# A change to a kernel

A Trainium2 kernel in raw Bass. Each change is traced through the code before it is run; then its result is given, and at the end why.

## The inputs

From the reference program:

~~~python
D_MODEL = 1024
BATCH = 1
SEQ = 1024
DEPTH = 2
DEC_BATCH = 8
DEC_SEQ = 4
PAST_LEN = 256
PAGE_SIZE = 128
N_A_LAYERS = DEPTH // 2
N_B_LAYERS = DEPTH - N_A_LAYERS
D_RNN = D_MODEL
N_RG_BLOCKS = 8
RG_BLOCK = D_RNN // N_RG_BLOCKS
RG_CONV_W = 4
RG_C = 8.0
HEAD_DIM = 64
N_HEADS = D_MODEL // (2 * HEAD_DIM)
D_K = N_HEADS * 2 * HEAD_DIM
D_V = N_HEADS * 2 * HEAD_DIM
ATTN_SCALE = HEAD_DIM ** -0.5
D_FF = 3 * D_MODEL
FFN_CONV_W = 3
N_BUCKETS = 32
MAX_DISTANCE = 128
Q_BLOCK = 128
EPS = 1e-6
NEG_INF = -1e30
kernel_name = 'yoco_rglru_diffattn_step'
~~~

The reference program's inputs, by name, type and shape:

~~~text
x_prompt: float32 [1, 1024, 1024]
x_sample: float32 [8, 4, 1024]
state_rglru_h: float32 [1, 8, 1024]
state_rglru_conv: float32 [1, 8, 3, 1024]
state_ffn_conv: float32 [2, 8, 2, 6144]
cache_k: float32 [20, 128, 8, 2, 64]
cache_v: float32 [20, 128, 8, 128]
page_table: int32 [8, 2]
rel_bias: float32 [32, 8]
norm_mix: float32 [2, 1024]
norm_ffn: float32 [2, 1024]
final_norm: float32 [1024]
rg_w_in: float32 [1, 1024, 2048]
rg_conv_w: float32 [1, 4, 1024]
rg_conv_b: float32 [1, 1024]
rg_w_a: float32 [1, 8, 128, 128]
rg_b_a: float32 [1, 1024]
rg_w_x: float32 [1, 8, 128, 128]
rg_b_x: float32 [1, 1024]
rg_lambda: float32 [1, 1024]
rg_w_out: float32 [1, 1024, 1024]
kv_norm: float32 [1024]
w_kv: float32 [1024, 2048]
attn_w_q: float32 [1, 1024, 1024]
lam_q1: float32 [1, 64]
lam_k1: float32 [1, 64]
lam_q2: float32 [1, 64]
lam_k2: float32 [1, 64]
attn_subln: float32 [1, 128]
attn_w_o: float32 [1, 1024, 1024]
ffn_w_up: float32 [2, 1024, 6144]
ffn_conv_w: float32 [2, 3, 6144]
ffn_conv_b: float32 [2, 6144]
ffn_w_down: float32 [2, 3072, 1024]
~~~

## The kernel

This version passes the check below. Parts that the changes do not touch are left out, as marked.

~~~python
from contextlib import ExitStack
import numpy as np
import concourse.bass as bass
from concourse import mybir
P = 128
D = 1024
KT = D // P
SEQ = 1024
NB, NS = 8, 4
TS = NB * NS
T = SEQ + TS
NCH = 3
CH = T // NCH
# ... lines 14 to 18 left out
HD = 64
DFF = 3072
FT = DFF // P
GROUPS = FT // 2
RW = 4
FW = 3
# ... lines 25 to 168 left out
C_RGB = C_RGW + RW * KT
# ... lines 170 to 179 left out
QUARTERS = 4
# ... lines 181 to 236 left out
BANK, TURN = places()
FINAL = 5 * KT
FLO = (0, 400, 800)
FW_ = (400, 400, 256)
def final_cols(c):
    return slice(FLO[c], FLO[c] + FW_[c])
def root_cols(c):
    return slice(FLO[c] // QUARTERS, (FLO[c] + FW_[c]) // QUARTERS)
# ... lines 245 to 248 left out
def program(nc, I, O, S):
# ... lines 250 to 252 left out
    with ExitStack() as ctx:
        top = [(nc.sbuf_base + 63) // 64 * 64]
        def at(name, shape, dt, offset):
            assert offset + 4 * int(np.prod(shape[1:])) <= nc.sbuf_usable_end, name
            return nc.alloc_sbuf_tensor_at(name, shape, dt, offset=offset)
# ... lines 258 to 274 left out
        COL = sb("columns", [P, NCOL])
        ONES = sb("ones", [P, P])
        IDENT = sb("ident", [P, P])
        PICK = sb("first_rows", [P, P])
        EPSC = sb("eps", [P, 1])
        CARRY = sb("carriers", [P, 15])
        HBA = sb("half_b_a", [P, KT])
        HBX = sb("half_b_x", [P, KT])
        SP2 = sb("softplus_twice", [P, KT])
        SPM = sb("softplus_minus_4", [P, KT])
        SPT = sb("softplus_tmp", [P, 4, KT])
        NLAM = sb("neg_lambda", [P, 4])
        SUBG = sb("subln_scaled", [P, 1])
# ... lines 288 to 295 left out
        RINV = sb("inverse_rms", [P, T])
        l0 = top[0]
        LINEW = 1088
        Z = [sb(f"line{i}", [P, LINEW]) for i in range(7)]
        sb("behind_lines", [P, 192])
        c0 = top[0]
        XC1 = sb("xc1", [P, LINEW])
# ... lines 303 to 320 left out
        CONVT = at("conv_tmp", [P, LINEW], F32,
                   n0 - 4 * LINEW)
# ... lines 323 to 326 left out
        def region(lo, hi):
            o = [lo]
            def place(name, shape, dt=F32):
                t = at(name, shape, dt, o[0])
                o[0] += (4 * int(np.prod(shape[1:])) + 31) // 32 * 32
# ... lines 332 to 337 stand in the diff
        W2LO = [wr(f"last_w_lo{s}", [P, KT, P], F32R) for s in range(2)]
        er = region(l0 + 7 * 4 * LINEW, f0)
        tiles_at = [region(h1, n0)] * 6 + [region(l0, l0 + 2 * 4 * LINEW)] * 6 + [er] * 12
        SHI, SLO = {}, {}
        for n, (j, s, low) in enumerate((j, s, low) for s in (1, 2, 3) for j in range(4) for low in range(2)):
            (SLO if low else SHI)[s, j] = tiles_at[n](f"s{s}_{'lo' if low else 'hi'}{j}", [P, CH], F32R)
# ... lines 344 to 349 left out
        zr, cr, fr = region(l0, c0), region(c0, c1), region(g0, end)
        RT = at("roots_by_third", [P, CH], F32, l0 + 5 * 4 * LINEW)
        RQ = at("roots_by_quarter", [P, QT + TS], F32, l0 + 3 * 4 * LINEW)
        QHI, QLO, KHI, KLO = ([] for _ in range(4))
        for p, place in enumerate((xr, yr)):
            for name, hi, lo in (("q", QHI, QLO), ("k", KHI, KLO)):
                hi.append(place(f"{name}_high{p}", [P, SEQ], F32R))
                lo.append(place(f"{name}_low{p}", [P, SEQ], F32R))
        KC = xr("k_pages", [P, NB * NPG, PAGE])
        VC = xr("v_pages", [P, NB * NPG, P])
        KS = xr("k_sample", [P, TS])
# ... lines 361 to 373 left out
        SMK = cr("sample_mask", [P, TS + 2])
        OQ = fr("o_q", [P, 2, 8, P])
        OSM = fr("o_sample", [P, NH, TS])
        OSQ = fr("o_sample_sq", [P, NH, TS])
        SW = fr("sample_w_t", [P, NPG, TS])
        SWN = fr("sample_w_new_t", [P, TS])
        SOUT = fr("sample_out", [P, SBB, P])
        SC1 = fr("sample_c1", [P, NPG, TS])
        SCN = fr("sample_c1_new", [TS, TS])
# ... lines 383 to 387 left out
        PS = ctx.enter_context(nc.psum_tensor("psum", [P, 8, 512], F32))
# ... lines 389 to 396 left out
        sq_done, sum_done, sum_mm, root_done = (
            sem(n) for n in ("sq_done", "sum_done", "sum_mm", "root_done"))
# ... lines 399 to 405 left out
        line_mm, line_read, row_out, line_out = (
            sem(n) for n in ("line_mm", "line_read", "row_out", "line_out"))
# ... lines 408 to 411 left out
        FULL = dict(u_state=2 * FT, u_used=2 * FT, tap_done=2 * FT, vc_ready=FT, gc_ready=FT, gg_ready=FT, hf_ready=FT,
                    hh_ready=FT, hl_ready=FT, tail_out=16, op_hi=len(OP), op_lo=LOWS["op_lo"], dve_lo=LOWS["dve_lo"], mm=len(STEP),
# ... lines 414 to 421 left out
            def at(self, name, n):
                return FSEMS[name], n + self.l * FULL[name]
# ... lines 424 to 443 left out
        pick_set, quarter_ready, spread_mm, spread_read = (
            sem(n) for n in ("pick_set", "quarter_ready", "spread_mm", "spread_read"))
        third_ready, third_mm, third_read = (
            sem(n) for n in ("third_ready", "third_mm", "third_read"))
# ... lines 448 to 460 left out
        def as_acc(line):
            return line.rearrange("p (c t) -> p c t", c=NCH)
# ... lines 463 to 517 left out
                wait_half(eng, l, op)
        def first_third(line):
            return line[:, FW - 1:FW - 1 + CH]
        def h_hi(f):
# ... lines 522 to 527 stand in the diff
            eng.wait_ge(ev_done, EV[e] + 1)
        def wait_event_read(eng, *e):
            eng.wait_ge(ev_free[BANK[e]], TURN[e] + 1)
        def wait_weights_read(eng, g):
# ... lines 532 to 550 left out
        def _(sp):
# ... lines 552 to 554 left out
            def pairs(lo, hi):
                for u in range(lo, hi):
# ... lines 557 to 612 left out
            def sample_bias(h):
                for r in range(NS):
                    off = REL0 - PAST - r
                    sp.dma_start(SBI[r:P:NS, TS:SCOLS + NS],
# ... lines 617 to 671 left out
            for c, lo in ((c, lo) for c in range(NCH) for lo in range(0, KT, 2)):
# ... lines 673 to 675 left out
                sp.dma_start(O["y"][:, lo:hi, cols], X[:, lo:hi, cols]).then_inc(y_out, 16)
            sp.wait_ge(y_out, 16 * NCH * KT // 2)
# ... lines 678 to 682 left out
        def _(pool):
            pool.memset(ONES[:, :], 1.0).then_inc(pool_const, 1)
            pool.memset(EPSC[:, :], EPS).then_inc(pool_const, 1)
# ... lines 686 to 742 left out
            def split_scaled(n):
                u = U_A + n
                s = u % 2
                if n < 2:
                    pool.wait_ge(*FS[0].at("mm", max(SLOTS_END[2 * n:2 * n + 2])))
# ... lines 748 to 762 left out
            def low_qk(n):
                h, k = divmod(n, 3)
                hi, lo = ((QHI, QLO), (KHI, KLO))[k]
                pool.wait_ge(qkh_done, 2 * h + k + 1)
                pool.tensor_tensor(lo[h % 2][:, :], RAW[n % 2][:, 0:SEQ], hi[h % 2][:, :].bitcast(F32),
# ... lines 768 to 786 left out
        def _(pe):
            def product(s, k, a, hi, lo, start, stop, whi=WHI, wlo=WLO):
                for c in range(NCH):
                    for w, r, first, final in ((whi, hi, True, False), (wlo, hi, False, False),
                                               (whi, lo, False, True)):
# ... lines 792 to 795 left out
            def unit(u, a, lows=None, release=False):
                pe.wait_ge(w_lo, whole(u))
                wait_room(pe, a)
                if lows is None and not release:
                    s = u % 2
                    for c in range(NCH):
                        cols = slice(c * CH, (c + 1) * CH)
# ... lines 803 to 809 left out
                for k in range(KT):
                    if lows is not None:
                        pe.wait_ge(nlo_done, lows + k + 1)
                    last = product(u % 2, k, a, XNH[:, k, :], XNL[:, k, :], k == 0, k == KT - 1)
                    if release and k < KT - 1:
# ... lines 815 to 830 stand in the diff
                pe.wait_ge(dve_const, 1)
                for c in range(2):
                    last = pe.matmul(PS[0:NH, 6 + c, :], TAB[:, :], HOT[:, c * 512:(c + 1) * 512],
                                     start=True, stop=True)
# ... lines 835 to 844 left out
            def first(j, ks):
                for k in ks:
                    for w, r in ((WHI, XNH), (WLO, XNH), (WHI, XNL)):
# ... lines 848 to 854 left out
                        for c in range(NCH):
# ... lines 856 to 867 left out
            norm_sum(0)
# ... lines 869 to 898 left out
            def ffn(l, norm, a_end):
                q = FS[l]
                def block(z, op, k, hi, lo, start):
# ... lines 902 to 904 left out
                    return pe.matmul(out, op_hi(op)[:, k, :], lo, start=False, stop=True, skip_group_check=True)
                def ready(op):
                    wait_low(pe, l, op)
                def straight(f, val):
                    if f:
                        pe.wait_ge(*q.at("k_read", 2 * f - 1 + val))
                    for k in range(KT):
# ... lines 912 to 915 left out
                        if k % 4 == 3:
                            last.then_inc(q["mm"], 1)
                def part(z, op, hi, lo, start):
                    ready(op)
                    for k in range(4):
                        last = block(z, op, k, hi[k], lo[k], start and k == 0)
                    last.then_inc(q["mm"], 1)
# ... lines 923 to 929 left out
                        pe.wait_ge(*q.at("s_lo", S_AT[3, s]))
                def pair(f):
                    a = up_banks(f)
# ... lines 933 to 939 stand in the diff
                            pe.wait_ge(*q.at("a_read", 2))
                        else:
                            pe.wait_ge(*q.at("x_read", outs_before(f)))
# ... lines 943 to 976 left out
                def first_pair():
                    wait_read(pe, a_end - 2)
                    def tiles(val, half, thirds):
                        op = (("b12", "b22") if val else ("b11", "b21"))[half], 0
                        ready(op)
                        for k in range(4 * half, 4 * half + 4):
                            if not val:
                                pe.wait_ge(*q.at("xl", k + 1))
                            for c in thirds:
                                cols = slice(c * CH, (c + 1) * CH)
                                last = block((2, 5, 7)[c] if val else (0, 1, 6)[c], op, k % 4, XNH[:, k, cols],
                                             XNL[:, k, cols], k == 0)
                        return last
# ... lines 990 to 999 stand in the diff
                        pe.wait_ge(*q.at(what, n))
                def down(g, outs, pair_before):
                    for o in outs:
# ... lines 1003 to 1017 left out
                        for c in range(NCH):
# ... lines 1019 to 1025 left out
                        last.then_inc(q["mm"], 1)
# ... lines 1027 to 1042 left out
            for k in range(KT):
                last = product((U_A + 1) % 2, k, A_A + 1, XNH[:, k, :], XNL[:, k, :], k == 0,
                               k == KT - 1)
                if k == 6:
                    pe.wait_ge(root_done, 4)
                    pe.wait_ge(sum_done, (KT - 1) * 3)
                    for c in range(NCH):
                        sums = pe.matmul(PS[32 * c:32 * (c + 1), 6, 0:CH], ONES[:, 0:32],
                                         Z[2][:, c * CH:(c + 1) * CH], start=True, stop=True)
                    sums.then_inc(sum_mm, 1)
# ... lines 1053 to 1059 stand in the diff
                    last = pe.matmul(PS[:, (6, 7, 2)[c], 0:CH], PICK[rows, :], RT[rows, :],
                                     start=True, stop=True)
                last.then_inc(third_mm, 1)
            pos = [0]
            def fill(n):
                for j in range(pos[0], min(pos[0] + n, PRODUCTS)):
                    q, k = divmod(j, KT)
                    m, c = divmod(q, NCH)
# ... lines 1068 to 1075 left out
                    s, cols = (U_A + m) % 2, slice(c * CH, (c + 1) * CH)
# ... lines 1077 to 1089 left out
            def scores(g):
# ... lines 1091 to 1101 left out
                for b in range(0, n, 512):
                    w = min(512, n - b)
                    for j, (q, k) in enumerate(((QHI, KHI), (QLO, KHI), (QHI, KLO))):
                        for c in range(2):
                            rows = slice(c * HD, (c + 1) * HD)
                            last = pe.matmul(PS[:, 2 + 2 * c + b // 512, 0:w],
                                             q[p][rows, i * P:(i + 1) * P], k[p][rows, b:b + w],
# ... lines 1109 to 1139 left out
            def sample_scores(h):
# ... lines 1141 to 1144 left out
                for bb in range(SBB):
                    for j in range(SG):
                        b = SG * bb + j
                        pe.matmul(PS[32 * j:32 * (j + 1), z, 0:TS], QP[:, 32 * b:32 * (b + 1)], KS[:, :],
                                  start=(bb == 0), stop=(bb == SBB - 1))
                for bb in range(SBB):
                    for j in range(SG):
                        b = SG * bb + j
                        last = pe.matmul(PS[32 * j:32 * (j + 1), z, TS:SCOLS],
# ... lines 1154 to 1157 left out
            def sample_weights(h):
                z = open_event("weights", h)
                pe.transpose(PS[0:TS, z, 3 * P:4 * P], RAW[(3 * h + 2) % 2][:, SEQ:T], IDENT[:, :])
                pe.wait_ge(spn_done, h + 1)
                pe.transpose(PS[0:TS, z, 0:P], SPR[:, 0:TS], IDENT[:, :])
                for g in range(NPG):
                    last = pe.transpose(PS[:, z, (g + 1) * P:(g + 2) * P],
                                        SPR[:, TS + g * P:TS + (g + 1) * P], IDENT[:, :])
# ... lines 1166 to 1191 left out
            def project(k, j, chunks):
# ... lines 1193 to 1195 left out
                for c in chunks:
                    cols = slice(c * CH, (c + 1) * CH)
# ... lines 1198 to 1203 left out
                                     start=False, stop=(k == KT - 1))
                if k == KT - 1:
                    last.then_inc(acc_done, 1)
# ... lines 1207 to 1213 stand in the diff
                if g >= 2:
                    turn_weights(g - 2)
                if g >= 3:
# ... lines 1217 to 1236 left out
            pe.matmul(PS[:, z, 0:NH * TS], ONES[:, :], OSQ[:, :, :].rearrange("p h t -> p (h t)"),
# ... lines 1238 to 1253 left out
            project(6, 0, range(NCH))
# ... lines 1255 to 1258 left out
            project(7, 0, range(NCH))
            for k in range(6, NH):
                project(k, 1, range(NCH))
# ... lines 1262 to 1292 left out
            def final_sums(c, z, line, first, end):
                n = FW_[c] // QUARTERS
                for j in range(QUARTERS):
                    lo = FLO[c] + n * j
                    last = pe.matmul(PS[32 * j:32 * (j + 1), z, 0:n], ONES[:, 0:32],
                                     line[:, lo:lo + n], start=first, stop=end)
                if end:
                    last.then_inc(fin_mm, 1)
            def final_spread(c, z):
                pe.wait_ge(fin_inv, c + 1)
                pe.wait_ge(picks_set, 1 + QUARTERS)
                n = FW_[c] // QUARTERS
                for j in range(QUARTERS):
# ... lines 1306 to 1308 left out
            pe.wait_ge(root_done, 8)
# ... lines 1310 to 1330 left out
        def _(act):
            step = Steps(act, act_step)
            def square(r, k):
                if k >= 2:
                    act.wait_ge(sum_done, (KT - 1) * r + max(1, k - 2))
                act.activation(squares(r, k), X[:, k, :], ACT.Square).then_inc(sq_done, 1)
            def high(gain, k):
# ... lines 1338 to 1344 stand in the diff
                act.activation(RINV[:, SEQ:T], PS[:, y, lo:lo + TS], ACT.Sqrt, bias=EPSC[:, :],
                               scale=1.0 / D).then_inc(root_done, 1)
            def norm_after_units(l, r, a0, gain, released):
                q = FS[l]
                def base(j):
                    act.activation(STMP[j][:, 0], X[:, j, CH:2 * CH], ACT.Copy, scale=col(gain + j)
                                   ).then_inc(q["s_base"], 1)
                def s_high(j, s):
                    act.wait_ge(*q.at("s_sum", 4 * j + s))
                    out = SHI[s, j] if s == 4 else SHI[s, j][:, :]
                    act.activation(out, STMP[j][:, s % 4], ACT.Copy).then_inc(q["s_hi"], 1)
                def row_high(k):
                    act.activation(XNH[:, k, :], X[:, k, :], ACT.Copy, scale=col(gain + k)).then_inc(q["xh"], 1)
# ... lines 1358 to 1376 left out
                row_high(KT - 1)
                act.activation(CARRY[:, 11 + 2 * l:12 + 2 * l], EPSC[:, :], ACT.Sqrt)
                for op in (("b12", 0), ("b22", 0)):
# ... lines 1380 to 1392 stand in the diff
                if OP[op] == EARLY:
                    act.wait_ge(*FS[l].at("op_lo", EARLY))
                act.activation(op_hi(op) if out is None else out, op_src(op), ACT.Copy).then_inc(FS[l]["op_hi"], 1)
            def top(l, op):
                if l and op[:2] == ("d", GROUPS - 1):
                    act.wait_ge(*FS[l].at("mm", STEP["p4", FT - 1] + 1))
                    wait_src(act, l, op)
                    weights_top(l, op, last_hi(op[2]))
                else:
                    act.wait_ge(*FS[l].at("mm", SLOT[op][1]))
                    wait_src(act, l, op)
                    weights_top(l, op)
            def copied(l, f, step):
                act.wait_ge(*FS[l].at("mm", STEP[step, f] + 1))
                z = up_banks(f) + (step == "p5")
                to = {"p1": Z[2][:, 0:CH], "p5": Z[4][:, FW - 1 + CH:FW - 1 + 2 * CH], "p6": Z[4][:, FW - 1:FW - 1 + CH]}
                act.activation(to[step], PS[:, z, 0:CH], ACT.Copy).then_inc(FS[l]["copied"], 1)
            act.wait_ge(pool_const, 4)
            act.activation(CARRY[:, 10:11], EPSC[:, :], ACT.Copy)
            def raw(n):
                act.wait_ge(sum_done, KT - 1)
                wait_acc(act, acc_rec(n))
                act.activation(as_acc((Z[1], Z[3])[n][:, 0:T]), acc(acc_rec(n)), ACT.Copy
                               ).then_inc(acc_free[acc_rec(n) % 2], 1)
            def bias_line():
                act.wait_ge(line_mm, 1)
                act.activation(BLN[:, 0:SEQ].rearrange("h (c n) -> h c n", c=2), PS[0:NH, 6:8, :],
                               ACT.Copy, scale=-1.0).then_inc(line_read, 1)
                act.wait_ge(line_read, 1)
                act.wait_ge(dve_const, 3)
                act.dma_start(S["row"], BLN[:, :]).then_inc(row_out, 16)
            def weights_high(u):
# ... lines 1425 to 1430 left out
                act.activation(WHI[:, s], WRAW[:, s], ACT.Copy).then_inc(w_hi, 1)
# ... lines 1432 to 1439 left out
            act.activation(SPT[:, 1], SPT[:, 0], ACT.Exp, scale=-1.0).then_inc(act_const, 1)
            root(0)
# ... lines 1442 to 1447 left out
            def tap(n):
                act.wait_ge(rec_used, n + 1)
                act.activation(samples(Z[4], RW - 1)[:, :, 0:RW - 1], RST[:, n], ACT.Copy
# ... lines 1451 to 1457 left out
                act.activation(taps_line(n)[:, 0:m], Z[4][:, 0:m], ACT.Identity, scale=col(C_RGW + n),
                               bias=col(C_RGB + n)).then_inc(rec_tap, 1)
            def xc_high(n):
# ... lines 1461 to 1463 left out
                act.activation(XCH[:, :], XCS[n % 2][:, 0:T], ACT.Copy).then_inc(xch_ready, 1)
# ... lines 1465 to 1468 left out
            def tanh_a(n):
# ... lines 1470 to 1474 left out
                act.activation(as_acc(Z[6][:, 0:T]), acc(acc_diag(n)), ACT.Tanh, scale=0.5,
                               bias=HBA[:, n:n + 1]).then_inc(acc_free[acc_diag(n) % 2], 1)
            def tanh_x(n):
                wait_acc(act, acc_diag(n) + 1)
                act.wait_ge(h_done, n + 1)
                act.activation(as_acc(Z[1][:, 0:T]), acc(acc_diag(n) + 1), ACT.Tanh, scale=0.5,
                               bias=HBX[:, n:n + 1]).then_inc(acc_free[(acc_diag(n) + 1) % 2], 1)
            def decay(n):
                wait_read(act, acc_diag(n))
                act.activation(Z[2][:, 0:T], Z[6][:, 0:T], ACT.Tanh, scale=SP2[:, n:n + 1],
                               bias=SP2[:, n:n + 1]).then_inc(s_ready, 1)
                act.activation(Z[3][:, 0:T], Z[6][:, 0:T], ACT.Exp, scale=SPM[:, n:n + 1],
                               bias=SPM[:, n:n + 1]).then_inc(exp_ready, 1)
            def decay_root(n):
                act.wait_ge(s_ready, n + 1)
                act.activation(Z[2][:, 0:T], Z[2][:, 0:T], ACT.Sqrt).then_inc(sqrt_ready, 1)
# ... lines 1491 to 1493 left out
            def y_high(k):
                act.wait_ge(y_done, k + 1)
                act.wait_ge(xn_free, k + 1) if k < KT - 1 else wait_acc(act, acc_gate(KT - 1))
                act.activation(XNH[:, k, :], Y[:, k, :], ACT.Copy).then_inc(nhi_done, 1)
# ... lines 1498 to 1549 left out
            def ffn(l):
                q = FS[l]
                m = SEQ + NB * (FW - 1 + NS)
                def state(f, v):
                    if f:
                        act.wait_ge(*q.at("u_used", 2 * f - 1 + v))
                    act.activation(samples(Z[4 + v], FW - 1)[:, :, 0:FW - 1], FST[:, v * FT + f], ACT.Copy
                                   ).then_inc(q["u_state"], 1)
                def tap(f, v):
# ... lines 1559 to 1563 left out
                    act.activation((Z[6], Z[3])[v][:, 0:m], Z[4 + v][:, 0:m], ACT.Identity,
                                   scale=col(w), bias=col(w + FW * 2 * FT)).then_inc(q["tap_done"], 1)
# ... lines 1566 to 1568 left out
                def high_h(f):
                    act.wait_ge(*q.at("hf_ready", f + 1))
                    if f == FT - 1:
                        act.wait_ge(*q.at("mm", STEP["p4", f] + 1))
                    elif f >= 3:
                        act.wait_ge(*q.at("mm", STEP["d", (f - 3) // 2, KT - 1] + 1))
                    act.activation(h_hi(f), Z[2][:, 0:T], ACT.Copy).then_inc(q["hh_ready"], 1)
# ... lines 1576 to 1634 left out
            for k in range(KT):
                act.wait_ge(*FS[0].at("x_read", KT * (GROUPS - 1) + k + 1))
                act.activation(XNH[:, k, :], X[:, k, :], ACT.Copy).then_inc(nhi_done, 1)
            act.dma_start(S["x"], X[:, :, :]).then_inc(x_out, 16)
            for k in range(KT):
                square(2, k)
            wait_acc(act, A_A)
            act.activation(as_acc(RAW[0][:, :]), acc(A_A), ACT.Copy).then_inc(acc_free[A_A % 2], 1)
# ... lines 1643 to 1649 stand in the diff
                h, k = divmod(n, 3)
                wait_raw(act, n)
                if h >= 2:
# ... lines 1653 to 1655 left out
                act.activation((QHI, KHI)[k][h % 2][:, :], RAW[n % 2][:, 0:SEQ], ACT.Copy
                               ).then_inc(qkh_done, 1)
            def sample_queries(h):
# ... lines 1659 to 1662 left out
                for c in range(2):
                    q = slice(c * HD, (c + 1) * HD)
                    for bb in range(SBB):
                        o = bb * (P + NS) + 8 * c
                        new = RAW[3 * h % 2][q, SEQ + bb * SG * NS:SEQ + (bb + 1) * SG * NS]
                        last = act.activation(
                            QP[q, o:o + P].rearrange("p (j y) -> p j y", j=SG)[:, :, 0:NS],
                            new.rearrange("p (j s) -> p j s", j=SG), ACT.Copy)
                last.then_inc(qs_done, 1)
            def keys_out(h):
# ... lines 1673 to 1676 left out
                act.activation(KS[:, :], RAW[n % 2][:, SEQ:T], ACT.Copy).then_inc(ks_done, 1)
            def values_out(h):
# ... lines 1679 to 1681 left out
                for half in range(2):
                    wait_event(act, "v", h, half)
                    act.activation(V[h % 2][:, 4 * half:4 * half + 4, :].rearrange("p t e -> p (t e)"),
                                   PS[:, bank(("v", h, half)), :], ACT.Copy
                                   ).then_inc(ev_free[BANK["v", h, half]], 1)
            def weights_back(g):
# ... lines 1688 to 1690 left out
                for half in range(halves(g)):
                    e = ("w", g, half)
                    wait_event(act, *e)
                    lo, hi = 512 * half, min(n, 512 * half + 512)
                    act.activation(WTS[g % 2][:, lo:hi], PS[:, bank(e), 0:hi - lo], ACT.Copy
                                   ).then_inc(ev_free[BANK[e]], 1)
            def exponentials(g):
                h, i = g // 8, tile_of(g)
                for c in range(2):
                    act.wait_ge(ttr_done, 2 * g + c + 1)
                    pr = PR[c][g % (4 - 2 * c)][:, 0:(i + 1) * P]
                    act.activation(pr, pr, ACT.Exp, scale=-1.0, bias=MX[:, g % 4, c:c + 1],
# ... lines 1703 to 1710 left out
            def deviation(h):
                act.wait_ge(var_done, h + 1)
                act.activation(SM[:, 2], SM[:, 1], ACT.Sqrt, scale=1.0 / P).then_inc(std_done, 1)
            def output_back(h, half):
# ... lines 1715 to 1718 left out
                act.activation(OTB[half][:, :], PS[:, bank(e), :], ACT.Copy,
                               scale=SUBG[:, :]).then_inc(ev_free[BANK[e]], 1)
# ... lines 1721 to 1723 left out
            def output_high(h, half):
                e = ("ot", h, half)
                wait_event(act, *e)
                act.activation(XNH[:, h, 512 * half:512 * (half + 1)], PS[:, bank(e), :], ACT.Copy,
                               scale=SUBG[:, :]).then_inc(nhi_done if half else oth_done, 1)
            def sample_exponentials(h):
                wait_event_read(act, "scores", h)
                act.activation(SPR[:, :], SPR[:, :], ACT.Exp, scale=-1.0, bias=SST[:, 0:1],
                               accum_out=SST[:, 1:2]).then_inc(sexp_done, 1)
            def sample_second(h):
# ... lines 1734 to 1737 left out
                for g in range(NPG + 1):
                    rows = TS if g == 0 else P
                    out = SCN[:, :] if g == 0 else SC1[:, g - 1, :]
                    act.activation(out.rearrange("p (j r) -> p j r", j=SG),
                                   PS[0:rows, bank(e), g * P:(g + 1) * P].rearrange(
# ... lines 1743 to 1750 left out
            def sample_back(h):
# ... lines 1752 to 1755 left out
                act.activation(SOUT[:, :, :].rearrange("p b e -> p (b e)"), PS[:, bank(e), 0:SBB * P],
                               ACT.Copy).then_inc(ev_free[BANK[e]], 1)
# ... lines 1758 to 1807 left out
            act.activation(OSQ[:, :, :].rearrange("p h t -> p (h t)"),
                           PS[:, bank(("squares",)), 0:NH * TS], ACT.Sqrt,
                           scale=1.0 / P, bias=EPSC[:, :]).then_inc(ev_free[BANK["squares",]], 1)
            weights_back(STEPS - 1)
            act.wait_ge(son_done, 1)
            act.activation(XNH[:, :, SEQ:T], OSM[:, :, :], ACT.Copy, scale=SUBG[:, :]
# ... lines 1814 to 1830 left out
            def final_root(c, z):
                act.wait_ge(fin_mm, c + 1)
                act.activation(RQ[:, root_cols(c)], PS[:, z, 0:FW_[c] // QUARTERS], ACT.Sqrt,
                               bias=EPSC[:, :], scale=1.0 / D).then_inc(fin_root, 1)
            act.activation(CARRY[:, 9:10], EPSC[:, :], ACT.Sqrt)
            for c in range(NCH):
# ... lines 1837 to 1844 left out
        def _(dve):
            step = Steps(dve, dve_step)
            MUL, ADD, SUB = ALU.mult, ALU.add, ALU.subtract
            def conv_first(src, tmp, taps, bias, hist):
                n = SEQ + NB * (hist + NS)
                if bias is not None:
                    step(dve.tensor_scalar(tmp[:, 0:n], src[:, 0:n], taps[0], bias, MUL, ADD))
# ... lines 1852 to 1861 left out
            def evac_line(a, line, hist, i=None, m=0):
# ... lines 1863 to 1865 left out
                dve.tensor_tensor(line[:, hist:hist + c2].rearrange("p (c t) -> p c t", c=2),
                                  PS[:, b:b + 2, 0:CH],
                                  RINV[:, 0:c2].rearrange("p (c t) -> p c t", c=2), MUL)
                dve.tensor_tensor(line[:, hist + c2:hist + SEQ], PS[:, b + 2, 0:left],
                                  RINV[:, c2:SEQ], MUL)
                dve.tensor_tensor(samples(line, hist)[:, :, hist:hist + NS],
                                  PS[:, b + 2, left:CH].rearrange("p (b s) -> p b s", b=NB),
                                  RINV[:, SEQ:T].rearrange("p (b s) -> p b s", b=NB), MUL
                                  ).then_inc(acc_free[a % 2], 1)
            def evac(a, line, i=None, m=0):
                wait_acc(dve, a, i, m)
                dve.tensor_tensor(as_acc(line), acc(a), as_acc(RINV[:, :]), MUL
                                  ).then_inc(acc_free[a % 2], 1)
            def add_square(r, k):
                if k:
                    dve.wait_ge(sq_done, KT * r + k + 1)
                    if k > 1:
                        dve.wait_ge(sum_done, (KT - 1) * r + k - 1)
                    dve.tensor_tensor(Z[2][:, 0:T], squares(r, 0) if k == 1 else Z[2][:, 0:T],
                                      squares(r, k), ADD).then_inc(sum_done, 1)
            def low(m, gain, k):
# ... lines 1887 to 1892 stand in the diff
            def low_plain(done, k):
                dve.wait_ge(nhi_done, done + k + 1)
                dve.tensor_tensor(XNL[:, k, :], X[:, k, :], XNH[:, k, :].bitcast(F32), SUB
                                  ).then_inc(nlo_done, 1)
# ... lines 1897 to 1905 left out
            dve.memset(PICK[:, :], 0.0).then_inc(pick_set, 1)
            dve.wait_ge(pick_set, 1)
            for j in range(QUARTERS):
                dve.memset(PICK[32 * j:32 * j + 1, :], 1.0).then_inc(pick_set, 1)
# ... lines 1910 to 1931 left out
            step(dve.reciprocal(TT, TT))
# ... lines 1933 to 1935 left out
            inverse(0)
# ... lines 1937 to 1950 left out
            def scaled_line(n):
                src = (TI, A_)[n]
                wait_read(dve, acc_rec(n))
                dve.tensor_tensor(REC[:, RW - 1:RW - 1 + SEQ], src[:, 0:SEQ], RINV[:, 0:SEQ], MUL)
                dve.tensor_tensor(samples(REC, RW - 1)[:, :, RW - 1:RW - 1 + NS],
                                  src[:, SEQ:T].rearrange("p (b s) -> p b s", b=NB),
                                  RINV[:, SEQ:T].rearrange("p (b s) -> p b s", b=NB), MUL
# ... lines 1958 to 2102 left out
            def norm_after_units(l, r, a0, gain):
# ... lines 2104 to 2115 left out
                def s_low(j, s):
                    dve.wait_ge(*q.at("s_hi", S_AT[j, s]))
                    hi, lo = (SHI[s, j], SLO[s, j]) if s == 4 else (SHI[s, j][:, :], SLO[s, j][:, :])
                    dve.tensor_tensor(lo, STMP[j][:, s % 4], hi.bitcast(F32), SUB).then_inc(q["s_lo"], 1)
# ... lines 2120 to 2139 left out
                    row_low(k)
                add_to_x(a0 + KT - 1, KT - 1)
                for s in (1, 2, 3):
                    s_low(2, s)
# ... lines 2144 to 2149 stand in the diff
                if l == 0:
# ... lines 2151 to 2157 stand in the diff
                c, o = final_piece(n)
                x = X[:, o, final_cols(c)]
                dve.wait_ge(fin_done, n + 1)
                dve.tensor_tensor(x, PS[:, n % 6, 0:FW_[c]], x, ADD).then_inc(fin_read, 1)
            def x_add(l, g, o):
                dve.wait_ge(*FS[l].at("mm", STEP["d", g, o] + 1))
# ... lines 2164 to 2166 left out
            def ffn(l, s_low):
                q = FS[l]
                h0, left = FW - 1, SEQ - 2 * CH
                def plain_third(f, v):
                    line = Z[4 + v]
                    dve.wait_ge(*q.at("mm", STEP[("k1b" if v else "k2b") if f else ("g2" if v else "v2"), f] + 1))
# ... lines 2173 to 2175 left out
                    dve.tensor_tensor(line[:, h0 + 2 * CH:h0 + SEQ], PS[:, z, 0:left], RINV[:, 2 * CH:SEQ], MUL)
                    dve.tensor_tensor(samples(line, h0)[:, :, h0:h0 + NS],
                                      PS[:, z, left:CH].rearrange("p (b s) -> p b s", b=NB),
                                      RINV[:, SEQ:T].rearrange("p (b s) -> p b s", b=NB), MUL
                                      ).then_inc(q["k_read"], 1)
                def gate_first(f):
                    line = Z[5][:, h0:h0 + CH]
                    dve.wait_ge(*q.at("copied", copies(f, "p1")))
                    dve.wait_ge(*q.at("mm", STEP["p2", f] + 1))
# ... lines 2185 to 2187 left out
                    step(dve.tensor_tensor(line, line, RINV[:, 0:CH], MUL))
                def value_first(f):
                    line = Z[4][:, h0:h0 + CH]
                    dve.wait_ge(*q.at("copied", copies(f, "p6")))
                    dve.wait_ge(*q.at("mm", STEP["p3", f] + 1))
                    dve.tensor_tensor(line, line, PS[:, up_banks(f) + 1, 0:CH], ADD).then_inc(q["b_read"], 1)
                def value_second(f):
                    line = Z[4][:, h0 + CH:h0 + 2 * CH]
                    dve.wait_ge(*q.at("copied", copies(f, "p5")))
                    dve.wait_ge(*q.at("mm", STEP["p7", f] + 1))
                    dve.tensor_tensor(line, line, PS[:, up_banks(f), 0:CH], ADD).then_inc(q["a_read"], 1)
                def value_scaled(f):
# ... lines 2200 to 2202 left out
                    step(dve.tensor_tensor(both, both, RINV[:, 0:2 * CH], MUL))
                def gate_second(f):
                    dve.wait_ge(*q.at("mm", STEP["p4", f] + 1))
                    dve.tensor_tensor(Z[5][:, h0 + CH:h0 + 2 * CH], PS[:, up_banks(f), 0:CH], RINV[:, CH:2 * CH],
                                      MUL).then_inc(q["a_read"], 1)
                def first_thirds(v, banks, read):
                    dve.wait_ge(*q.at("mm", STEP["g2" if v else "v2", 0] + 1))
                    for c in range(2):
                        dve.tensor_tensor(Z[4 + v][:, h0 + c * CH:h0 + (c + 1) * CH], PS[:, banks[c], 0:CH],
                                          RINV[:, c * CH:(c + 1) * CH], MUL).then_inc(q[read[c]], 1)
# ... lines 2213 to 2322 left out
            dve.memset(VS[:, :], 0.0).then_inc(q_zero, 1)
            dve.memset(SWN[:, :], 0.0).then_inc(q_zero, 1)
            dve.wait_ge(mask_in, 16)
            step(dve.scalar_tensor_tensor(CROW[:, :], SMK[:, TS + 1:TS + 2], NLAM[:, 3:4],
# ... lines 2327 to 2335 stand in the diff
            evac(A_A + 1, RAW[1][:, :])
            def low_first(n):
                hi, lo = ((QHI, QLO), (KHI, KLO))[n]
                dve.wait_ge(qkh_done, n + 1)
                dve.tensor_tensor(lo[0][:, :], RAW[n][:, 0:SEQ], hi[0][:, :].bitcast(F32), SUB
# ... lines 2341 to 2354 left out
            def evac_chunks(upto):
                for q in range(taken[0], upto):
                    m, c = divmod(q, NCH)
                    n = m + 2
                    cols = slice(c * CH, (c + 1) * CH)
# ... lines 2360 to 2362 left out
                    if n % 3 == 0:
                        dve.scalar_tensor_tensor(RAW[n % 2][:, cols], PS[:, chunk_bank(q), 0:CH], -HD ** -0.5,
                                                 RINV[:, cols], MUL, MUL).then_inc(raw_done, 1)
                    else:
                        dve.tensor_tensor(RAW[n % 2][:, cols], PS[:, chunk_bank(q), 0:CH], RINV[:, cols], MUL
# ... lines 2368 to 2396 left out
            def combine(g):
# ... lines 2398 to 2402 left out
                step(dve.reciprocal(SM[:, 3, 0:1], SSUM[:, h % 2, 1, i:i + 1]))
# ... lines 2404 to 2415 left out
            def scaled(h):
                dve.wait_ge(std_done, h + 1)
                step(dve.reciprocal(SM[:, 2], SM[:, 2]))
# ... lines 2419 to 2421 left out
            def sample_biases(h):
                dve.wait_ge(sb_in, 16 * NS * (h + 1))
                dve.tensor_tensor(SBI[:, 0:TS].rearrange("p (b s) -> p b s", b=NB),
                                  SBI[:, SCOLS:SCOLS + NS].unsqueeze(1).to_broadcast([P, NB, NS]),
                                  SMK[:, 0:TS].rearrange("p (b s) -> p b s", b=NB), ADD
# ... lines 2427 to 2546 left out
            def final_inverse(c):
                dve.wait_ge(fin_root, c + 1)
                dve.reciprocal(RQ[:, root_cols(c)], RQ[:, root_cols(c)]).then_inc(fin_inv, 1)
# ... lines 2550 to 2622 left out
def kernel(x_prompt, x_sample, state_rglru_h, state_rglru_conv, state_ffn_conv, cache_k, cache_v,
# ... lines 2624 to 2643 left out
    columns = cols(
        f["norm_mix"][0], f["norm_ffn"][0], f["kv_norm"], f["norm_mix"][1], f["norm_ffn"][1],
        f["final_norm"], *f["rg_conv_w"][0], f["rg_conv_b"][0], f["rg_b_a"][0], f["rg_b_x"][0],
        f["rg_lambda"][0], f["attn_subln"][0], *f["ffn_conv_w"][0], f["ffn_conv_b"][0],
        *f["ffn_conv_w"][1], f["ffn_conv_b"][1])
# ... lines 2649 to 2668 left out
    I = {k: nc.dram_tensor(f"in_{k}", v.shape, dt.from_np(v.dtype), kind="ExternalInput").ap()
         for k, v in inputs.items()}
    O = {k: nc.dram_tensor(f"out_{k}", s, dt.float32, kind="ExternalOutput").ap()
         for k, s in _OUTPUTS.items()}
    S = {k: nc.dram_tensor(f"scratch_{k}", s, dt.float32, kind="Internal").ap()
         for k, s in {"x": (P, KT, T), "row": (NH, LINE), "line": (NH, P * LINE),
                       "o": (P, NH, SEQ)}.items()}
# ... lines 2676 to 2678 left out
    def rows(a):
# ... lines 2680 to 2690 left out
~~~

## The check

Each version is built for the chip and then run in the instruction-level simulator with its race detector on. The run must end, and the outputs must be finite and agree with the reference within bounds. A version can fail by a data race, a semaphore race, a deadlock, NaN or inf, wrong values, a read of memory that it has not written, or a refusal by the build. The simulator fills memory that was never written with NaN and refuses most reads of bytes that still belong to an earlier tile. The race detector takes semaphore waits and drains, with what follows from them, as order. Queue order serves between TensorE's matmuls and transposes, except in the row-tile case below; on another engine it does not order a compute instruction's write after an earlier compute instruction's read, whatever the distance. It also counts as data races, when nothing orders them, two engines on one PSUM bank and 32-partition quadrant, reads included; two matmuls from different row tiles of one tiling mode into one bank and quadrant; and two Pool instructions in which different Q7 cores both read or both write the same 16 partitions, the cores being counted from each operand's start partition. A wait on an engine's compute instruction covers its earlier compute instructions. Most reads of SBUF or PSUM bytes last written under another tensor's name are refused, padding included.

## Change 1, to the kernel above

~~~diff
--- before.py
+++ after.py
@@ -332,6 +332,7 @@
                 assert o[0] <= hi, name
                 return t
             return place
+        SROOT = at("roots_in_sum_line", [P, CH], F32, l0 + 2 * 4 * LINEW)
         PICKS = at("first_rows_apart", [P, QUARTERS, P], F32, l0 + 4 * 4 * LINEW)
         wr = region(n0, n1)
         W2HI = [wr(f"last_w_hi{s}", [P, KT, P], F32R) for s in range(2)]
@@ -522,6 +523,12 @@
             return XNH[:, KT - 1, :] if f == FT - 1 else HHI[:, f % 3, :]
         def h_lo(f):
             return XNL[:, KT - 1, :] if f == FT - 1 else HLO[:, f % 3, :]
+        def spreads(r):
+            return 3 if r == 1 else 7
+        def spread_pieces():
+            b = SEQ - 2 * CH >> 1
+            return [(0, PS[:, 3, 0:CH], 0, CH), (1, PS[:, 4, 0:CH], 0, CH), (2, PS[:, 3, CH:CH + b], 0, b),
+                    (2, PS[:, 4, CH:CH + b], b, b), (2, PS[:, 0, CH:CH + TS], 2 * b, TS)]
         def squares(r, k):
             return Z[(3, 6)[k % 2] if r % 2 else k % 2][:, 0:T]
         def wait_event(eng, *e):
@@ -815,16 +822,32 @@
                         last.then_inc(xn_free, 1)
                 last.then_inc(acc_done, 1)
             def norm_sum(r):
-                z, y, lo = (6, 2, CH) if r == 0 else (3, 5, CH)
-                if r:
-                    pe.wait_ge(root_done, 2 * r)
-                if r == 1:
-                    pe.wait_ge(line_read, 1)
+                z, y, lo = 6, 2, CH
                 pe.wait_ge(sum_done, (KT - 1) * (r + 1))
                 pe.matmul(PS[:, z, :], ONES[:, :], Z[2][:, 0:512], start=True, stop=True)
                 pe.matmul(PS[:, z + 1, :], ONES[:, :], Z[2][:, 512:SEQ], start=True, stop=True)
                 pe.matmul(PS[:, y, lo:lo + TS], ONES[:, :], Z[2][:, SEQ:T], start=True, stop=True
                           ).then_inc(sum_mm, 1)
+            def norm_thirds(r):
+                pe.wait_ge(root_done, 2 * r)
+                if r == 1:
+                    pe.wait_ge(line_read, 1)
+                pe.wait_ge(sum_done, (KT - 1) * (r + 1))
+                for c in range(NCH):
+                    last = pe.matmul(PS[32 * c:32 * (c + 1), 3, 0:CH], ONES[:, 0:32],
+                                     Z[2][:, c * CH:(c + 1) * CH], start=True, stop=True)
+                last.then_inc(sum_mm, 1)
+            def norm_spread(r):
+                pe.wait_ge(pick_set, 1 + QUARTERS)
+                pe.wait_ge(third_ready, r)
+                for i, (c, out, lo, n) in enumerate(spread_pieces()):
+                    if i == 2:
+                        pe.wait_ge(third_mm, spreads(r) - 1)
+                    rows = slice(32 * c, 32 * (c + 1))
+                    last = pe.matmul(out, PICK[rows, :], SROOT[rows, lo:lo + n], start=True, stop=True)
+                    if i < 2:
+                        last.then_inc(third_mm, 1)
+                last.then_inc(third_mm, 1)
             def bias_line():
                 pe.wait_ge(root_done, 2)
                 pe.wait_ge(tab_in, 32)
@@ -933,7 +956,7 @@
                     b, c = a + 1, a + 2
                     def p1():
                         if f == 1:
-                            pe.wait_ge(root_done, 2 * norm + 2)
+                            pe.wait_ge(third_read, 2 * norm)
                         elif half_down(f - 1):
                             pe.wait_ge(*q.at("x_read", outs_before(f) - 1))
                         elif f == 2:
@@ -990,10 +1013,9 @@
                     tiles(0, 0, range(NCH)).then_inc(q["mm"], 1)
                     tiles(0, 1, range(NCH)).then_inc(q["mm"], 1)
                     wait_read(pe, a_end - 1)
-                    norm_sum(norm)
-                    tiles(1, 0, (0, 2))
-                    pe.wait_ge(root_done, 2 * norm + 2)
-                    tiles(1, 0, (1,)).then_inc(q["mm"], 1)
+                    norm_thirds(norm)
+                    tiles(1, 0, range(NCH)).then_inc(q["mm"], 1)
+                    norm_spread(norm)
                     tiles(1, 1, range(NCH)).then_inc(q["mm"], 1)
                 def free_of_pair(f):
                     for what, n in (("a_read", 2 * f + 2), ("b_read", f + 1), ("c_read", f + 1)):
@@ -1053,7 +1075,7 @@
             last.then_inc(acc_done, 1)
             def spread_roots():
                 pe.wait_ge(pick_set, 1 + QUARTERS)
-                pe.wait_ge(third_ready, 1)
+                pe.wait_ge(third_ready, 2)
                 wait_read(pe, A_A)
                 for c in range(NCH):
                     rows = slice(32 * c, 32 * (c + 1))
@@ -1207,7 +1229,7 @@
             fill(KT)
             spread_roots()
             fill(LEAD - KT)
-            pe.wait_ge(third_read, 2)
+            pe.wait_ge(third_read, 4)
             for g in range(STEPS):
                 h, t = divmod(g, 8)
                 scores(g)
@@ -1338,7 +1360,12 @@
                 act.activation(XNH[:, k, :], X[:, k, :], ACT.Copy, scale=col(gain + k)
                                ).then_inc(nhi_done, 1)
             def root(r):
-                z, y, lo = (6, 2, CH) if r == 0 else (3, 5, CH)
+                if r:
+                    act.wait_ge(sum_mm, r + 1)
+                    act.activation(SROOT[0:32 * NCH, :], PS[0:32 * NCH, 3, 0:CH], ACT.Sqrt,
+                                   bias=EPSC[0:32 * NCH, :], scale=1.0 / D).then_inc(root_done, 2)
+                    return
+                z, y, lo = 6, 2, CH
                 act.wait_ge(sum_mm, r + 1)
                 act.activation(RINV[:, 0:SEQ].rearrange("p (b t) -> p b t", b=2), PS[:, z:z + 2, :],
                                ACT.Sqrt, bias=EPSC[:, :], scale=1.0 / D).then_inc(root_done, 1)
@@ -1380,13 +1407,19 @@
                     act.wait_ge(acc_done, a0 + KT)
                     wait_src(act, l, op)
                     weights_top(l, op)
+                root(r)
                 for s in (2, 1, 3):
                     s_high(3, s)
                 top(l, ("b11", 1))
                 top(l, ("b21", 1))
-                root(r)
                 act.activation(CARRY[:, 12 + 2 * l:13 + 2 * l], EPSC[:, :], ACT.Gelu_apprx_tanh)
                 act.wait_ge(*q.at("mm", STEP["v1", 0] + 1))
+                act.wait_ge(third_mm, spreads(r))
+                act.activation(RINV[:, 0:2 * CH].rearrange("p (c t) -> p c t", c=2), PS[:, 3:5, 0:CH], ACT.Copy
+                               ).then_inc(third_read, 1)
+                act.activation(RINV[:, 2 * CH:SEQ].rearrange("p (c t) -> p c t", c=2),
+                               PS[:, 3:5, CH:CH + (SEQ - 2 * CH) // 2], ACT.Copy)
+                act.activation(RINV[:, SEQ:T], PS[:, 0, CH:CH + TS], ACT.Copy).then_inc(third_read, 1)
                 for j in range(4):
                     s_high(j, 4)
             def weights_top(l, op, out=None):
@@ -1643,7 +1676,7 @@
             act.wait_ge(sum_mm, 3)
             act.activation(RT[0:32 * NCH, :], PS[0:32 * NCH, 6, 0:CH], ACT.Sqrt, bias=EPSC[0:32 * NCH, :],
                            scale=1.0 / D).then_inc(root_done, 2)
-            act.wait_ge(third_mm, 1)
+            act.wait_ge(third_mm, 4)
             act.activation(RINV[:, 0:2 * CH].rearrange("p (b t) -> p b t", b=2), PS[:, 6:8, 0:CH], ACT.Copy
                            ).then_inc(third_read, 1)
             def high_qk(n):
@@ -1887,6 +1920,11 @@
                 dve.wait_ge(nhi_done, KT * m + k + 1)
                 dve.scalar_tensor_tensor(XNL[:, k, :], X[:, k, :], col(gain + k),
                                          XNH[:, k, :].bitcast(F32), MUL, SUB).then_inc(nlo_done, 1)
+            def inverse_thirds(r):
+                dve.wait_ge(root_done, 2 * r + 2)
+                dve.reciprocal(SROOT[0:32 * NCH, :], SROOT[0:32 * NCH, :]).then_inc(third_ready, 1)
+            def inverse_spread(r):
+                dve.wait_ge(third_read, 2 * r)
             def inverse(r):
                 dve.wait_ge(root_done, 2 * r + 2)
                 step(dve.reciprocal(RINV[:, :], RINV[:, :]))
@@ -2144,6 +2182,7 @@
                 add_square(r, KT - 1)
                 row_low(KT - 1)
                 s_sums(3)
+                inverse_thirds(r)
                 for s in (2, 1, 3):
                     s_low(3, s)
                 weight_low(l, ("b11", 1))
@@ -2151,7 +2190,7 @@
                     dve.wait_ge(rg_out, 32)
                 first_sums(l, 1)
                 weight_low(l, ("b21", 1))
-                inverse(r)
+                inverse_spread(r)
                 return s_low
             first_lows = norm_after_units(0, 1, A_OUT, C_GFFN0)
             def final_add(n):
@@ -2327,9 +2366,9 @@
                                           SMK[:, TS:TS + 1], MUL, ADD))
             dve.wait_ge(root_done, 6)
             dve.reciprocal(RT[0:32 * NCH, :], RT[0:32 * NCH, :]).then_inc(third_ready, 1)
-            dve.wait_ge(third_mm, 1)
+            dve.wait_ge(third_mm, 4)
             dve.tensor_copy(RINV[:, 2 * CH:T], PS[:, 2, 0:CH]).then_inc(third_read, 1)
-            dve.wait_ge(third_read, 2)
+            dve.wait_ge(third_read, 4)
             wait_read(dve, A_A)
             dve.scalar_tensor_tensor(RAW[0][:, :], RAW[0][:, :], -HD ** -0.5, RINV[:, :], MUL, MUL
                                      ).then_inc(q0_ready, 1)
~~~

### Trace

1. Inventory, in diff order.
- SROOT: [128, 352] at `l0 + 2 * 4 * LINEW`, the bytes of Z[2].
- `spreads`, `spread_pieces`: five pieces on PSUM banks 3, 4, 3, 4, 0.
- `norm_sum`: now r=0 only, on banks 6, 7, 2.
- `norm_thirds`, `norm_spread`: new PE code on bank 3, then banks 3, 4, 0, with third_mm and third_ready.
- `p1` at f=1: waits third_read instead of root_done.
- `first_pair`: bank 5 no longer waits for the root, and the spread sits between v1 and v2.
- `spread_roots` waits third_ready 2, and PE waits third_read 4 before the steps.
- ACT: `root(r)` for odd r writes SROOT and moves ahead of `s_high(3, s)` and the two tops. RINV is copied from PSUM after v1.
- r=2: third_mm 1 becomes 4 on ACT and DVE, and third_read 2 becomes 4.
- DVE: `inverse_thirds` before `s_low(3, s)`, `inverse_spread` in place of `inverse(r)`.

2. Counts. The printed call has r=1. The constants (`root_done, 8`, `spreads` 3 or 7) fit r=3 for layer 1.
- root_done: r=0 gives 2, r=1 adds 2 (4), r=2 adds 2 (6), r=3 adds 2 (8). `norm_thirds` waits 2 and 6, `inverse_thirds` waits 4 and 8, r=2 waits 4 and 6. These agree.
- sum_mm: 1, 2, 3, 4, against ACT's `r + 1` and 3.
- third_ready: 1, 2, 3, against PE waits 1, 2, 3.
- third_mm: r=1 gives 1, 2, 3. `spread_roots` increments once outside its loop, giving 4. r=3 gives 5, 6, 7. `spreads(r) - 1` is 2 and 6; the whole waits are 3, 4, 7.
- third_read: r=1 gives 2, ACT and DVE at r=2 give 4, r=3 gives 6. `2 * norm` is 2 and 6.

Could a later increment meet an earlier wait? Each round's increments lie behind the preceding round's waits in the data chain, so the values stay unambiguous.

3. Geometry. `SEQ - 2 * CH >> 1` is (1024 - 704) >> 1 = 160. The pieces of third 2 take SROOT columns 0:160, 160:320 and 320:352, filling the third exactly. ACT copies banks 3:5 columns 0:352 into RINV 0:704, columns 352:512 into 704:1024, and bank 0 columns 352:384 into 1024:1056. Each output ends at or before column 512, inside one bank. The order (c t) puts bank 3 first, matching the pieces.

4. SROOT against Z[2]. Z[2] holds the sum of squares. PE reads it in `norm_thirds`, whose last matmul increments sum_mm. ACT waits `sum_mm, r + 1` before writing SROOT, so write-after-read is ordered. ACT writes rows 0:96 over all 352 columns under the name SROOT, DVE inverts the same rows after root_done, and PE reads rows 0:32, 32:64, 64:96 after third_ready. Every row has a writer under that name. Who next writes Z[2]? ACT's p1 copy waits for a later PE step, which covers the spread. DVE's ffn work follows `dve.wait_ge(third_read, 2 * r)`, itself after `third_mm, spreads(r)`. The printed line at `high_h` reads Z[2] as the hidden row, which needs fresh values anyway. The remaining f=0 writers of Z[2] are left out.

5. Row tiles. PICK[rows] has K=32 at partitions 32c, so row tiles 0, 1 and 2 are used. Pieces 0 and 1 go to banks 3 and 4, which are distinct. Pieces 2 to 4 come from row tile 2 and touch banks 3 and 4 again. Is anything between them? At i=2, `pe.wait_ge(third_mm, spreads(r) - 1)` waits for both earlier increments, attached to the matmuls themselves. Pieces 2 to 4 share a row tile, so queue order serves. Bank 3 was earlier written by `norm_thirds` with full rows; the third_ready chain through sum_mm orders that, and covers the earlier full-row tiles in bank 0 as well.

6. Written bits. A matmul with start clears the bits of its whole bank on all written quadrants, not the data; the Trainium skill's PSUM page states this. Piece 2 on bank 3 leaves columns 0:352 intact. Piece 4 clears bank 0, which holds the gate product in columns 0:352. Is that group still open? `tiles(0, 0, ...)` and `tiles(0, 1, ...)` run k=0..7 to the end before `norm_thirds`, so no further addition lands there. In `norm_thirds` the three matmuls sit in quadrants 0, 1 and 2, each clearing only its own.

7. Bank collisions. While ACT reads bank 3 for the root, PE runs the value tiles in banks 2, 5 and 7. While ACT reads banks 3, 4 and 0 for RINV, PE may run `tiles(1, 1, ...)`, again 2, 5, 7. Can DVE read bank 0 (gate thirds) during PE's piece 4 or ACT's copy? DVE calls its ffn reads only after `inverse_spread`, and third_read's second increment sits on the bank 0 copy. The next pair's p1 at f=1 waits the same value. Bank 5's removed root wait guarded only the old sample sums at bank 5, which are gone; `wait_read(pe, a_end - 1)` still stands before banks 2, 5, 7 and 3. Layer 0's `line_read` wait is kept.

8. Deadlock through the moved blocks. ACT at `root(r)` needs sum_mm, so PE must finish `tiles(0, *)`. Those need b11,0 and b12,0, and xl up to 8, where `row_low(KT - 1)` precedes `inverse_thirds` on DVE. Does the low of b12,0 come from a part of DVE now behind `inverse_thirds`? The printed DVE tail after that point has only `s_low(3, s)`, b11,1, `first_sums` and b21,1. The low half of b12,0 comes from unprinted code, probably Pool, and whether Pool waits there on something now delayed cannot be read. A dependence on layer-half-1 operands would be odd, since b12,0 is consumed before them.

9. The rest of the cycle. After root, ACT does `s_high(3, s)`; `s_sums(3)` is ahead of `inverse_thirds` on DVE, so it is available. DVE then does `s_low(3)`, b11,1, `first_sums`, b21,1, each following ACT's tops, none waiting on third_read. ACT's tops wait on slots freed by early steps: before the change they preceded the root, on which v1 depended, so they cannot need v1. ACT then waits v1, which PE signals without the root, and third_mm, which needs only `inverse_thirds`. DVE's final wait follows. The circle is open.

10. RINV. Writers are three ACT copies; the last increment covers the middle one, which has none. The copies come later than the old root did, so older readers are still behind them. DVE reads only after third_read, and no reciprocal is lost, since SROOT is inverted before spreading. ACT may read PSUM and write SBUF in fp32. The root's operands start at partition 0 and span 96 partitions, a form already used for RT.

11. Values. PICK rows 32j are one and the others zero, so each spread picks one finite row of the inverse root. Sums use ONES[:, 0:32], giving equal rows in each quadrant. Scale 1/D and EPSC are unchanged.

12. Weighing. No fault is met. The riskiest new access is that of pieces 2 and 3 into banks 3 and 4 from another row tile, closed by `pe.wait_ge(third_mm, spreads(r) - 1)`; next comes bank 0, closed by `inverse_spread`. The residual doubt is the unseen Pool order behind b12,0, which could give a hang. The forecast is a pass.

Verdict before the run: it passes the check (chance of passing: 80 in 100).

### Result

The version passed the check. It also gave the right result on a Trainium2 chip.

## Why change 1 passed

A near version failed with a data race:

~~~text
PsumBankConflict: PSUM bank conflict (core 0): PE WRITE(psum) and the earlier PE WRITE(psum) both use PSUM bank 3, partitions 0-31, and nothing orders them: the earlier instruction is PE instruction #1989 and engine PE is only synchronized with PE instructions through #1952. PSUM collision: two Tensor Engine matmuls from different row tiles (stationary operands at SBUF partitions 0 and 64, tiling mode 32x128) write the same PSUM bank quadrant (partitions 0-127 and 0-127) without ordering. The PE array runs different row tiles of one tiling mode concurrently; on trn2 this is NRT error 1004 (PSUM_COLLISION) at 4 or more fp32 columns per matmul and silently wrong sums at 1-2 columns.
[cut]
~~~

From that version to this one (the hunks that bear on the fault; 4 others are left out):

~~~diff
--- before.py
+++ after.py
@@ -524,4 +524,6 @@
         def h_lo(f):
             return XNL[:, KT - 1, :] if f == FT - 1 else HLO[:, f % 3, :]
+        def spreads(r):
+            return 3 if r == 1 else 7
         def spread_pieces():
             b = SEQ - 2 * CH >> 1
@@ -839,7 +841,11 @@
                 pe.wait_ge(pick_set, 1 + QUARTERS)
                 pe.wait_ge(third_ready, r)
-                for c, out, lo, n in spread_pieces():
+                for i, (c, out, lo, n) in enumerate(spread_pieces()):
+                    if i == 2:
+                        pe.wait_ge(third_mm, spreads(r) - 1)
                     rows = slice(32 * c, 32 * (c + 1))
                     last = pe.matmul(out, PICK[rows, :], SROOT[rows, lo:lo + n], start=True, stop=True)
+                    if i < 2:
+                        last.then_inc(third_mm, 1)
                 last.then_inc(third_mm, 1)
             def bias_line():
~~~

The weak place is `norm_spread`. Its pieces take `PICK[rows, :]` and `SROOT[rows, ...]` at partitions 0, 32 and 64, so they run in different row tiles. Pieces 0 and 2 both write PSUM bank 3, and pieces 1 and 3 both write bank 4, on all four quadrants.

The near version looped over `spread_pieces()` with no wait between the pieces. Its message names two PE writes to bank 3 from stationary operands at SBUF partitions 0 and 64, tiling mode 32x128, with nothing ordering them. That fits piece 0 against the first third-2 piece; the tile positions point to them, although the message does not name the source lines.

Here pieces 0 and 1 each carry `last.then_inc(third_mm, 1)`, and at i == 2 PE runs `pe.wait_ge(third_mm, spreads(r) - 1)`: 2 for r=1, and 6 for r=3 by count. Pieces 2 to 4 share one row tile, so queue order serves among them. Pieces 0 and 1 use different banks.

The deciding rule is the Trainium skill's PSUM page, agreeing with the message: different row tiles of one tiling mode may not write one bank and quadrant at once, and software must order them. The simulator enforces it; this version was also right on the chip.

The trace in hindsight. The forecast was right. Step 5 decided it: distinct row tiles, shared banks, closed by the `third_mm` wait.

Step 8 is false in "Those need b11,0 and b12,0": `(("b12", "b22") if val else ("b11", "b21"))[half]` gives the gate tiles b11,0 and b21,0, while b12,0 feeds the first value tiles. So b12,0 is not needed for `sum_mm`; PE needs it only for v1, behind `norm_thirds`. Step 8 also says the DVE tail "has only" four items, but `dve.wait_ge(rg_out, 32)` is printed there for l == 0. Step 9's "each following ACT's tops" is false for `s_low(3, s)`: it waits on `s_hi`, and ACT issues `s_high(3, s)` before the two tops.

Step 12 carries the b12,0 doubt onward. Steps 8 and 9 rested partly on left-out lines, with Pool a guess; the completed run settles that no hang follows.

To carry over. When matmuls that take different 32-row slices in one tiling mode write the same PSUM bank and quadrant, check for a semaphore wait or an explicit drain between the row tiles, since PE queue order does not separate them.
